# A change to a kernel

A Trainium2 kernel in Tile for eight cores. Each change is traced through the code before it is run; then its result is given, and at the end why.

## The inputs

From the reference program:

~~~python
D_MODEL = 1024
BATCH = 1
SEQ = 512
DEPTH = 1
N_HEADS = 8
HEAD_DIM = 64
ATTN_WIDTH = N_HEADS * HEAD_DIM
MOBA_BLOCK = 256
MOBA_TOPK = 3
Q_CHUNK = 128
SSM_GROUP = 16
SSM_GROUPS = 32
SSM_WIDTH = SSM_GROUP * SSM_GROUPS
SSM_STATE = 64
DT_MIN = 1e-3
DT_MAX = 1e-1
D_FF = 2816
EPS = 1e-6
IN_WIDTH = 3 * ATTN_WIDTH + SSM_WIDTH + 2 * D_MODEL
SPLIT_POINTS = (ATTN_WIDTH, 2 * ATTN_WIDTH, 3 * ATTN_WIDTH, 3 * ATTN_WIDTH + SSM_WIDTH,
                3 * ATTN_WIDTH + SSM_WIDTH + D_MODEL)
kernel_name = "hybrid_moba_s5_macaron"
_drawn_inputs = setup_float32
def setup_float32(seed: int = 0) -> dict:
    key = jax.random.key(0)
    ks = jax.random.split(key, 32)
    L = DEPTH
    f32 = jnp.float32
    def w(k, shape, fan_in):
        return jax.random.normal(k, shape, f32) * fan_in ** -0.5
    def gain(k, shape):
        return 1.0 + 0.02 * jax.random.normal(k, shape, f32)
    n = jnp.arange(SSM_STATE, dtype=f32)
    lam_re = -0.5 + 0.01 * jax.random.normal(ks[10], (L, SSM_GROUPS, SSM_STATE), f32)
    lam_im = math.pi * n + 0.01 * jax.random.normal(ks[11], (L, SSM_GROUPS, SSM_STATE), f32)
    log_dt = jax.random.uniform(ks[12], (L, SSM_GROUPS), f32, math.log(DT_MIN), math.log(DT_MAX))
    return {
        "x": jax.random.normal(ks[0], (BATCH, SEQ, D_MODEL), f32),
        "ffn1_norm": gain(ks[1], (L, D_MODEL)),
        "ffn1_w_gate": w(ks[2], (L, D_MODEL, D_FF), D_MODEL),
        "ffn1_w_up": w(ks[3], (L, D_MODEL, D_FF), D_MODEL),
        "ffn1_w_down": w(ks[4], (L, D_FF, D_MODEL), D_FF),
        "mix_norm": gain(ks[5], (L, D_MODEL)),
        "w_in": w(ks[6], (L, D_MODEL, IN_WIDTH), D_MODEL),
        "w_attn_up": w(ks[7], (L, ATTN_WIDTH, D_MODEL), ATTN_WIDTH),
        "ssm_lambda_re": lam_re,
        "ssm_lambda_im": lam_im,
        "ssm_log_dt": log_dt,
        "ssm_b_re": w(ks[13], (L, SSM_GROUPS, SSM_STATE, SSM_GROUP), 2 * SSM_GROUP),
        "ssm_b_im": w(ks[14], (L, SSM_GROUPS, SSM_STATE, SSM_GROUP), 2 * SSM_GROUP),
        "ssm_c_re": w(ks[15], (L, SSM_GROUPS, SSM_GROUP, SSM_STATE), 2 * SSM_STATE),
        "ssm_c_im": w(ks[16], (L, SSM_GROUPS, SSM_GROUP, SSM_STATE), 2 * SSM_STATE),
        "ssm_d": jax.random.normal(ks[17], (L, SSM_WIDTH), f32),
        "w_ssm_glu": w(ks[18], (L, SSM_WIDTH, 2 * D_MODEL), SSM_WIDTH),
        "w_out": w(ks[19], (L, D_MODEL, D_MODEL), D_MODEL),
        "ffn2_norm": gain(ks[20], (L, D_MODEL)),
        "ffn2_w_gate": w(ks[21], (L, D_MODEL, D_FF), D_MODEL),
        "ffn2_w_up": w(ks[22], (L, D_MODEL, D_FF), D_MODEL),
        "ffn2_w_down": w(ks[23], (L, D_FF, D_MODEL), D_FF),
        "final_norm": gain(ks[24], (D_MODEL,)),
    }
def setup_float32(seed=0):
    import zlib
    import numpy as np
    out = dict(_drawn_inputs(seed))
    spreads = {}
    factors = {'ffn1_norm': 6.06,
     'mix_norm': 8.0,
     'ssm_lambda_re': 64.0,
     'ssm_lambda_im': 42.76,
     'ssm_log_dt': 44.16,
     'ssm_b_re': 61.216,
     'ssm_b_im': 62.296,
     'ssm_c_re': 60.176,
     'ssm_c_im': 61.352,
     'ffn2_norm': 7.618,
     'final_norm': 8.142}
    for name, (base, spread) in spreads.items():
        noise = np.random.default_rng([zlib.crc32(name.encode()), seed]).standard_normal(out[name].shape)
        drawn = base * np.exp(spread * noise) if base else spread * noise
        out[name] = __import__('jax').numpy.asarray(drawn.astype(out[name].dtype))
    for name, factor in factors.items():
        out[name] = (out[name] * factor).astype(out[name].dtype)
    return out
def setup_inputs():
    return {k: jnp.asarray(v).astype(jnp.bfloat16) for k, v in setup_float32(0).items()}
~~~

## The kernel

This version passes the check below. Parts that the changes do not touch are left out, as marked.

~~~python
import math
import numpy as np
import ml_dtypes
import concourse.bass as bass
from concourse import mybir
from concourse.libnrt import CoreAddress, get_dma_mask_from_physical, logical_to_physical_core_id
ACT = mybir.ActivationFunctionType
ALU = mybir.AluOpType
AX = mybir.AxisListType
BF = mybir.dt.bfloat16
F32 = mybir.dt.float32
FH = mybir.dt.float16
XS = 1.0 / 16.0
AS = 1.0 / 32.0
GROUPS = [list(range(8))]
ALL8 = ("core_a", "core_b", "hbm")
EPS = 1e-6
FT = (128, 128, 96)
FO = (0, 128, 256)
PB = (0, 1, 6, 7)
def input_shard_spec():
    return {
# ... lines 23 to 37 left out
def kernel(tc, ins, outs):
# ... lines 39 to 59 left out
    with tc.tile_pool(name="wp", bufs=1) as wp, tc.tile_pool(name="sp", bufs=1) as sp, tc.tile_pool(
        name="wk", bufs=2
    ) as wk, tc.tile_pool(name="ps", bufs=1, space=bass.MemoryType.PSUM) as pp, tc.manual_schedule(
        engines={mybir.EngineType.PE, mybir.EngineType.DVE, mybir.EngineType.Activation, mybir.EngineType.SP}
    ):
        turn = [0, 0]
        def bank(n, shape, dtype=F32):
            return pp.tile(shape, dtype, name=f"bk{n}", tag=f"bk{n}")
        def psum(shape, dtype=F32):
            turn[0] += 1
            return bank((turn[0] - 1) % 6, shape, dtype)
        def psum2(shape, dtype=F32):
            turn[1] += 1
            return bank(6 + (turn[1] - 1) % 2, shape, dtype)
        I32 = mybir.dt.int32
        def rsqrt(o, v, shape, name):
            b = wk.tile(shape, I32, name=name + "b")
            yield nc.vector.tensor_scalar(b[:], v.bitcast(I32), 1, None, op0=ALU.logical_shift_right)
            yield nc.vector.tensor_scalar(o.bitcast(I32), b[:], -1.0, 1597463007.0, op0=ALU.mult, op1=ALU.add)
            a = wk.tile(shape, F32, name=name + "a")
            for _ in range(2):
                yield nc.vector.tensor_tensor(a[:], o, o, op=ALU.mult)
                yield nc.vector.scalar_tensor_tensor(a[:], a[:], -0.5, v, op0=ALU.mult, op1=ALU.mult)
                yield nc.vector.scalar_tensor_tensor(o, a[:], 1.5, o, op0=ALU.add, op1=ALU.mult)
        def interleave(*chains):
            live = [iter(c) for c in chains]
            while live:
                for c in list(live):
                    if next(c, live) is live:
                        live.remove(c)
        gn1_row = sp.tile([8, 128], BF, name="gn1_row")
        nc.scalar.dma_start(out=gn1_row[:], in_=ins["ffn1_norm"][0, :].rearrange("(k p) -> k p", p=128))
        zero = sp.tile([128, 512], BF, name="zero")
        nc.vector.memset(zero[:], 0.0)
        def keep_clock(n, ps_):
            for _ in range(n):
                nc.tensor.matmul(ps_[:], zero[:, 0:128], zero[:], start=True, stop=True)
        psz = psum([128, 512])
        keep_clock(5, psz)
        ident_t = sp.tile([128, 128], BF, name="ident_t")
        nc.gpsimd.memset(ident_t[:], 0.0)
        nc.gpsimd.affine_select(
            out=ident_t[:], in_=ident_t[:], compare_op=ALU.not_equal, fill=1.0, base=0, pattern=[[-1, 128]],
            channel_multiplier=1,
        )
        ident = ident_t[:]
        xr = sp.tile([128, 4, 1024], BF, name="xr", tag="t0")
        wg1 = wp.tile([128, 8, 352], BF, name="wg1", tag="wgt")
        wu1 = wp.tile([128, 8, 352], BF, name="wu1", tag="wut")
# ... lines 109 to 117 left out
        cf = sp.tile([128, 329], F32, name="cf")
        nc.sync.dma_start(out=cf[:], in_=cf_d[:, :])
        cbf = sp.tile([128, 384], BF, name="cbf")
        nc.sync.dma_start(out=cbf[:], in_=cbf_d[:, :])
        xo = sp.tile([64, 1024], BF, name="xo")
        nc.sync.dma_start(out=xo[:], in_=ins["x"][0, bass.ds(pid * 64, 64), :])
        wd1 = wp.tile([128, 3, 1024], BF, name="wd1")
        nc.sync.dma_start(out=wd1[:, 0:2, :], in_=ins["ffn1_w_down"][0, 0:256, :].rearrange("(k p) d -> p k d", p=128))
        nc.sync.dma_start(out=wd1[0:96, 2, :], in_=ins["ffn1_w_down"][0, 256:352, :])
        lam = sp.tile([128, 2, 3], BF, name="lam")
        ldv = ins["ssm_log_dt"][0].rearrange("(a b) -> b a", b=2)
        for b in range(2):
            nc.gpsimd.dma_start(out=lam[b * 64:(b + 1) * 64, :, 2:3], in_=ldv[b, :].partition_broadcast(64).unsqueeze(2))
        nc.gpsimd.dma_start(out=lam[:, :, 0:1], in_=ins["ssm_lambda_re"][0].rearrange("(a b) p -> (b p) a", b=2).unsqueeze(2))
        nc.gpsimd.dma_start(out=lam[:, :, 1:2], in_=ins["ssm_lambda_im"][0].rearrange("(a b) p -> (b p) a", b=2).unsqueeze(2))
        mask = cbf[:, 128:256]
        jd = cbf[:, 256:384]
# ... lines 135 to 138 left out
        gn_row = sp.tile([16, 128], BF, name="gn_row")
        for i, n in enumerate(("mix_norm", "ffn2_norm")):
            nc.sync.dma_start(out=gn_row[i * 8:(i + 1) * 8, :], in_=ins[n][0, :].rearrange("(k p) -> k p", p=128))
        warm = sp.tile([1, 8], F32, name="warm")
        nc.vector.memset(warm[:], 0.0)
        def act_table(func):
            nc.scalar.activation(out=warm[:], in_=warm[:], func=func)
        act_table(ACT.Exp)
        bld = sp.tile([128, 2, 2, 16], BF, name="bld")
        for i, n in enumerate(("ssm_b_re", "ssm_b_im")):
            nc.gpsimd.dma_start(out=bld[:, i, :, :], in_=ins[n][0].rearrange("(a b) p h -> (b p) a h", b=2))
        cld = sp.tile([32, 2, 128], BF, name="cld")
        for i, n in enumerate(("ssm_c_re", "ssm_c_im")):
            for a in range(2):
                nc.gpsimd.dma_start(
                    out=cld[a * 16:(a + 1) * 16, i, :].rearrange("h (b p) -> h b p", b=2),
                    in_=ins[n][0, 2 * a:2 * a + 2].rearrange("b h p -> h b p"),
                )
        dld = sp.tile([128, 4], BF, name="dld")
        dv = ins["ssm_d"][0].rearrange("(g h) -> h g", h=16)
        for l in range(8):
            nc.gpsimd.dma_start(out=dld[l * 16:(l + 1) * 16, :], in_=dv)
        wi = wp.tile([128, 8, 512], BF, name="wi")
        wiv = ins["w_in"][0].rearrange("(k p) f -> p k f", p=128)
# ... lines 163 to 168 left out
        qa = sp.tile([66, 512], FH, name="qa")
        ka = sp.tile([66, 512], FH, name="ka")
        nc.sync.dma_start(out=ka[64:66, :], in_=kb_d[bass.ds(pid, 1), 0:2, :].rearrange("o r s -> (o r) s"))
        nc.sync.dma_start(out=qa[64:66, :], in_=kb_d[0, 2:4, :])
        wau = wp.tile([128, 4, 1024], BF, name="wau")
        wgl = wp.tile([128, 4, 2048], BF, name="wgl")
# ... lines 175 to 179 left out
        wo = wp.tile([128, 8, 1024], BF, name="wo")
        wg2 = wp.tile([128, 8, 352], BF, name="wg2", tag="wgt")
        wu2 = wp.tile([128, 8, 352], BF, name="wu2", tag="wut")
        wd2 = wp.tile([128, 3, 1024], BF, name="wd2")
        identh = sp.tile([128, 128], FH, name="identh")
        nc.vector.tensor_copy(identh[:], ident)
        idxs = sp.tile([128, 128], BF, name="idxs")
        nc.vector.tensor_scalar(idxs[:], ident, XS, None, op0=ALU.mult)
        onesm = sp.tile([128, 128], BF, name="onesm")
        nc.vector.memset(onesm[:], 1.0 / 1024.0)
        selb = sp.tile([128, 4, 240], FH, name="selb")
        nc.gpsimd.memset(selb[:], 0.0)
        nc.gpsimd.affine_select(
            out=selb[64:128, :, 112:128], in_=selb[64:128, :, 112:128], compare_op=ALU.not_equal, fill=1.0,
            base=0, pattern=[[-16, 4], [-1, 16]], channel_multiplier=1,
        )
        sel2 = sp.tile([128, 8, 112], FH, name="sel2")
        nc.gpsimd.memset(sel2[:], 0.0)
        nc.gpsimd.affine_select(
            out=sel2[:, :, 48:64], in_=sel2[:, :, 48:64], compare_op=ALU.not_equal, fill=1.0,
            base=0, pattern=[[-16, 8], [-1, 16]], channel_multiplier=1,
        )
        pb = sp.tile([128, 2, 2, 240], FH, name="pb")
        nc.gpsimd.memset(pb[:], 0.0)
        gn = sp.tile([128, 24], F32, name="gn")
        g1x = sp.tile([128, 8], F32, name="g1x")
        ssx = sp.tile([128, 16], F32, name="ssx")
        rsx = sp.tile([128, 4], F32, name="rsx")
        hT = sp.tile([128, 8, 512], FH, name="hT", tag="t2")
        psgu = [psum([128, 512]) for _ in range(4)]
        pst = {}
        def xtrans(k):
            pst[k] = psum2([128, 512], BF)
            for t in range(4):
                nc.tensor.transpose(pst[k][:, t * 128:(t + 1) * 128], xr[:, t, k * 128:(k + 1) * 128], ident)
        def xsquares(q):
            for t in range(4):
                junk = wk.tile([128, 256], BF, name="junk")
                xv = xr[:, t, q * 256:(q + 1) * 256]
                acc = ssx[:, 4 * t + q:4 * t + q + 1]
                if t == 0 or (t == 1 and q < 3):
                    nc.scalar.activation(out=junk[:], in_=xv, func=ACT.Square, accum_out=acc)
                else:
                    nc.vector.scalar_tensor_tensor(junk[:], xv, 1.0, xv, op0=ALU.mult, op1=ALU.mult, accum_out=acc)
        def xquarter(q):
            for k in (2 * q, 2 * q + 1):
                xtrans(k)
            if q == 0:
                psg = psum([128, 8], BF)
                nc.tensor.transpose(psg[:], gn1_row[:], ident[0:8, 0:8])
                nc.vector.tensor_scalar(g1x[:], psg[:], XS, None, op0=ALU.mult)
            else:
                xsquares(q)
            k = 2 * q
            if q < 3:
                nc.vector.tensor_scalar(hT[:, k, :], pst[k][:], g1x[:, k:k + 1], None, op0=ALU.mult)
            else:
                nc.scalar.activation(out=hT[:, k, :], in_=pst[k][:], func=ACT.Copy, scale=g1x[:, k:k + 1])
            k += 1
# ... lines 239 to 241 left out
        def gu1(q, fs):
            for f in fs:
                for k in (2 * q, 2 * q + 1):
                    for i, w in enumerate((wg1, wu1)):
                        nc.tensor.matmul(
                            psgu[2 * f + i][0:FT[f], :], w[:, k, FO[f]:FO[f] + FT[f]], hT[:, k, :],
                            start=(k == 0), stop=(k == 7),
                        )
        lamf = sp.tile([128, 2, 3], F32, name="lamf")
        lr = lamf[:, :, 0]
        li = lamf[:, :, 1]
        dt = sp.tile([128, 2], F32, name="dt")
# ... lines 254 to 263 left out
        msx = sp.tile([128, 4], F32, name="msx")
        def rms0():
            yield nc.vector.tensor_reduce(
                out=msx[:], in_=ssx[:].rearrange("p (t h) -> p t h", h=4), axis=AX.X, op=ALU.add
            )
            yield nc.vector.tensor_scalar(
                msx[:], msx[:], XS * XS / 1024.0, EPS * XS * XS, op0=ALU.mult, op1=ALU.add
            )
            yield from rsqrt(rsx[:], msx[:], [128, 4], "rx")
        lrdt = sp.tile([128, 2], F32, name="lrdt")
        th = sp.tile([128, 2], F32, name="th")
        MAGIC = 12582912.0
        C1 = 6.28125
        C2 = 2 * math.pi - C1
        PI = 3.1415925
        def reduce_angle(ang, shape, name):
            n = wk.tile(shape, F32, name=name + "n")
            yield nc.vector.tensor_scalar(n[:], ang, 1.0 / (2 * math.pi), MAGIC, op0=ALU.mult, op1=ALU.add)
            yield nc.vector.tensor_scalar(n[:], n[:], -MAGIC, None, op0=ALU.add)
            yield nc.vector.scalar_tensor_tensor(ang, n[:], -C1, ang, op0=ALU.mult, op1=ALU.add)
            yield nc.vector.scalar_tensor_tensor(ang, n[:], -C2, ang, op0=ALU.mult, op1=ALU.add)
        sines = []
        def sincos(ang, shape, sin_out, cos_out, name):
            m = wk.tile(shape, F32, name=name + "m")
            m2 = wk.tile(shape, F32, name=name + "m2")
            yield nc.vector.tensor_scalar(m[:], ang, math.pi / 2, -2 * math.pi, op0=ALU.is_gt, op1=ALU.mult)
            yield nc.vector.tensor_scalar(m2[:], ang, PI, -PI, op0=ALU.min, op1=ALU.max)
            yield nc.vector.scalar_tensor_tensor(m[:], ang, math.pi / 2, m[:], op0=ALU.add, op1=ALU.add)
            yield nc.vector.tensor_scalar(m[:], m[:], PI, -PI, op0=ALU.min, op1=ALU.max)
            sines.append((sin_out, m2))
            sines.append((cos_out, m))
        def emit_sines():
            while sines:
                o, m = sines.pop(0)
                nc.scalar.activation(out=o, in_=m[:], func=ACT.Sin)
        sh9 = [128, 2, 9]
        mg = sp.tile(sh9, F32, name="mg")
        ph = sp.tile(sh9, F32, name="ph")
        den = sp.tile([128, 2], F32, name="den")
        tq = sp.tile([128, 2], F32, name="tq")
        ar = sp.tile(sh9, F32, name="ar")
        ai = sp.tile(sh9, F32, name="ai")
        rs0 = sp.tile([128, 512], F32, name="rs0")
        sh64 = [128, 2, 64]
        an64 = sp.tile(sh64, F32, name="an64")
        cosT = sp.tile(sh64, F32, name="cosT")
        sinT = sp.tile(sh64, F32, name="sinT")
        jb = jramp.unsqueeze(1).to_broadcast(sh9)
        def poles():
            yield nc.vector.tensor_tensor(den[:], lr, lr, op=ALU.mult)
            yield nc.vector.tensor_tensor(tq[:], li, li, op=ALU.mult)
            yield nc.vector.tensor_tensor(den[:], den[:], tq[:], op=ALU.add)
            yield nc.vector.tensor_tensor(th[:], li, dt[:], op=ALU.mult)
            yield nc.vector.tensor_tensor(lrdt[:], lr, dt[:], op=ALU.mult)
            yield nc.vector.tensor_tensor(ph[:], th[:].unsqueeze(2).to_broadcast(sh9), jb, op=ALU.mult)
            yield nc.vector.tensor_tensor(mg[:], lrdt[:].unsqueeze(2).to_broadcast(sh9), jb, op=ALU.mult)
            nc.scalar.activation(out=mg[:], in_=mg[:], func=ACT.Exp)
            act_table(ACT.Silu)
            yield nc.vector.reciprocal(den[:], den[:])
            yield from reduce_angle(ph[:], sh9, "r9")
            yield from sincos(ph[:], sh9, ai[:], ar[:], "s9")
        def phases():
            yield nc.vector.tensor_tensor(
                an64[:], ph[:, :, 8:9].to_broadcast(sh64), cramp.unsqueeze(1).to_broadcast(sh64), op=ALU.mult
            )
            yield from reduce_angle(an64[:], sh64, "r64")
            yield from sincos(an64[:], sh64, sinT[:], cosT[:], "s64")
        interleave(rms0(), poles())
        emit_sines()
        rsh = sp.tile([128, 4], FH, name="rsh")
        nc.vector.tensor_copy(rsh[:], rsx[:])
        psrb = psum([128, 512])
        for t in range(4):
            nc.tensor.matmul(
                psrb[:, t * 128:(t + 1) * 128], rsh[:, t:t + 1].to_broadcast([128, 128]), identh[:], start=True, stop=True
            )
        nc.scalar.copy(out=rs0[:], in_=psrb[:])
        gu1(3, (1,))
        def tail(wg, wu, rhs, pa, pb_):
            for k in range(8):
                for i, w in enumerate((wg, wu)):
                    for h in range(2):
                        nc.tensor.matmul(
                            pa[h * 64:h * 64 + 64, i, :], w[:, k, 256:320], rhs(k, h, 2),
                            start=(k == 0 and i == 0), stop=(k == 7), skip_group_check=True,
                        )
            for k in range(8):
                for i, w in enumerate((wg, wu)):
                    for q in range(4):
                        nc.tensor.matmul(
                            pb_[q * 32:q * 32 + 32, i, :], w[:, k, 320:352], rhs(k, q, 4),
                            start=(k == 0 and i == 0), stop=(k == 7), skip_group_check=True,
                        )
        rst = sp.tile([128, 384], F32, name="rst")
        def tail_scales(rs):
            for h in range(2):
                r = slice(h * 64, h * 64 + 64)
                nc.gpsimd.tensor_copy(rst[r, 0:256], rs[r, h * 256:h * 256 + 256])
            for q in range(4):
                r = slice(q * 32, q * 32 + 32)
                nc.gpsimd.tensor_copy(rst[r, 256:384], rs[r, q * 128:q * 128 + 128])
        def tail_glu(pa, pb_, o):
            for p, c0, n, parts in ((pa, 0, 256, 2), (pb_, 256, 128, 4)):
                r = rst[:, c0:c0 + n]
                tg = wk.tile([128, 512], F32, name="tg")
                nc.vector.tensor_tensor(tg[:, 0:n], p[:, 0, :], r, op=ALU.mult)
                sg = wk.tile([128, 512], FH, name="sg")
                nc.scalar.activation(out=sg[:, 0:n], in_=tg[:, 0:n], func=ACT.Silu)
                tu = wk.tile([128, 512], FH, name="tu", tag="tu")
                nc.vector.scalar_tensor_tensor(tu[:, 0:n], p[:, 1, :], AS, r, op0=ALU.mult, op1=ALU.mult)
                w = 128 // parts
                for i in range(parts):
                    src = slice(i * w, i * w + w)
                    dst = slice(0, 64) if parts == 2 else slice(64, 96)
                    nc.vector.tensor_tensor(
                        o(None, dst, i, parts), o(sg[:, 0:n], src, i, parts), o(tu[:, 0:n], src, i, parts), op=ALU.mult
                    )
        tail_scales(rs0)
        pta, ptb = psum2([128, 2, 256]), psum2([128, 2, 128])
        tail(wg1, wu1, lambda k, i, n: hT[:, k, i * 512 // n:(i + 1) * 512 // n], pta, ptb)
        act1 = sp.tile([128, 3, 512], FH, name="act1")
        def glu(n, pg, pu, rs, o):
            tg = wk.tile([128, 512], F32, name="tg")
            nc.vector.tensor_tensor(tg[0:n, :], pg[0:n, :], rs[0:n, :], op=ALU.mult)
            sg = wk.tile([128, 512], FH, name="sg")
            nc.scalar.activation(out=sg[0:n, :], in_=tg[0:n, :], func=ACT.Silu)
            tu = wk.tile([128, 512], FH, name="tu", tag="tu")
            nc.vector.scalar_tensor_tensor(tu[0:n, :], pu[0:n, :], AS, rs[0:n, :], op0=ALU.mult, op1=ALU.mult)
            return lambda: nc.vector.tensor_tensor(o(0), o(sg), o(tu), op=ALU.mult)
        nc.gpsimd.tensor_tensor(ar[:], ar[:], mg[:], op=ALU.mult)
        nc.gpsimd.tensor_tensor(ai[:], ai[:], mg[:], op=ALU.mult)
        nr = sp.tile([128, 2], F32, name="nr")
        t3 = sp.tile([128, 2], F32, name="t3")
        fr = sp.tile([128, 2], F32, name="fr")
        fi = sp.tile([128, 2], F32, name="fi")
        nc.gpsimd.tensor_scalar(nr[:], ar[:, :, 1], -1.0, None, op0=ALU.add)
        nc.gpsimd.tensor_tensor(fr[:], nr[:], lr, op=ALU.mult)
        nc.gpsimd.tensor_tensor(tq[:], ai[:, :, 1], li, op=ALU.mult)
        nc.gpsimd.tensor_tensor(fi[:], ai[:, :, 1], lr, op=ALU.mult)
        nc.gpsimd.tensor_tensor(t3[:], nr[:], li, op=ALU.mult)
        nc.gpsimd.tensor_tensor(fr[:], fr[:], tq[:], op=ALU.add)
        nc.gpsimd.tensor_tensor(fi[:], fi[:], t3[:], op=ALU.subtract)
        nc.gpsimd.tensor_tensor(fr[:], fr[:], den[:], op=ALU.mult)
        nc.gpsimd.tensor_tensor(fi[:], fi[:], den[:], op=ALU.mult)
        def run(chain):
            interleave(chain)
        def cmul(V, o_r, o_i, xr_, xi_, yr_, yi_, shape, name, neg=None):
            a1 = sp.tile(shape, F32, name="cm1" + name, tag="cm1" + name)
            a2 = sp.tile(shape, F32, name="cm2" + name, tag="cm2" + name)
            yield V.tensor_tensor(a1[:], xr_, yr_, op=ALU.mult)
            yield V.tensor_tensor(a2[:], xi_, yi_, op=ALU.mult)
            yield V.tensor_tensor(o_r, a1[:], a2[:], op=ALU.subtract)
            a3 = sp.tile(shape, F32, name="cm3" + name, tag="cm3" + name)
            a4 = sp.tile(shape, F32, name="cm4" + name, tag="cm4" + name)
            yr_, yi_ = neg or (yr_, yi_)
            yield V.tensor_tensor(a3[:], xr_, yi_, op=ALU.mult)
            yield V.tensor_tensor(a4[:], xi_, yr_, op=ALU.mult)
            yield V.tensor_tensor(o_i, a3[:], a4[:], op=ALU.add)
        bb = sp.tile([128, 2, 2, 16], F32, name="bb")
        sh16 = [128, 2, 16]
        run(cmul(
            nc.gpsimd, bb[:, 0], bb[:, 1], fr[:].unsqueeze(2).to_broadcast(sh16), fi[:].unsqueeze(2).to_broadcast(sh16),
            bld[:, 0], bld[:, 1], sh16, "bb",
        ))
        for i in range(2):
            nc.gpsimd.tensor_copy(pb[:, :, i, 112:128], bb[:, i])
        fin_ = []
        for f in range(2):
            fin_.append(glu(128, psgu[2 * f], psgu[2 * f + 1], rs0, lambda v, f=f: act1[:, f, :] if v == 0 else v[:]))
        for q in fin_:
            q()
        tail_glu(pta, ptb, lambda v, r, i, n: act1[r, 2, i * 512 // n:(i + 1) * 512 // n] if v is None else v[r, :])
        psg2 = psum([128, 16], BF)
        nc.tensor.transpose(psg2[:], gn_row[:], ident[0:16, 0:16])
        nc.scalar.copy(out=gn[:, 8:24], in_=psg2[:])
        psc = psum([128, 2, 32], BF)
        for i in range(2):
            nc.tensor.transpose(psc[:, i, :], cld[:, i, :], ident[0:32, 0:32])
        cc_ = sp.tile([128, 2, 2, 16], F32, name="cc_")
        nc.scalar.copy(out=cc_[:].rearrange("p i a h -> p (i a h)"), in_=psc[:].rearrange("p i x -> p (i x)"))
        ccn = sp.tile([128, 2, 2, 16], F32, name="ccn")
        nc.scalar.mul(ccn[:], cc_[:], -1.0)
        pso = psum([128, 8, 64], BF)
        for k in range(8):
            nc.tensor.transpose(pso[:, k, :], xo[:, k * 128:(k + 1) * 128], ident[0:64, 0:64])
        xoT = sp.tile([128, 8, 64], BF, name="xoT")
        nc.scalar.copy(out=xoT[:], in_=pso[:])
        dec = sp.tile([128, 2, 2, 64], F32, name="dec")
        for a in range(2):
            nc.vector.tensor_copy(dec[:, a], mg[:, a:a + 1, 8:9].to_broadcast([128, 2, 64]))
        nc.vector.memset(dec[:, :, :, 0:1], 0.0)
        ab = [sp.tile([128, 2, 8, 16], FH, name=f"ab{a}") for a in range(2)]
        ca = [sp.tile([128, 2, 9, 16], FH, name=f"ca{a}") for a in range(2)]
        s8 = [128, 8, 16]
        s9 = [128, 9, 16]
        def ab_chain(V, a):
            return cmul(
                V, ab[a][:, 0], ab[a][:, 1],
                ar[:, a, 0:8].unsqueeze(2).to_broadcast(s8), ai[:, a, 0:8].unsqueeze(2).to_broadcast(s8),
                bb[:, 0, a].unsqueeze(1).to_broadcast(s8), bb[:, 1, a].unsqueeze(1).to_broadcast(s8), s8, "ab",
            )
        def ca_chain(a):
            return cmul(
                nc.vector, ca[a][:, 0], ca[a][:, 1],
                ar[:, a, :].unsqueeze(2).to_broadcast(s9), ai[:, a, :].unsqueeze(2).to_broadcast(s9),
                cc_[:, 0, a].unsqueeze(1).to_broadcast(s9), cc_[:, 1, a].unsqueeze(1).to_broadcast(s9), s9, f"ca{a}",
                neg=(ccn[:, 0, a].unsqueeze(1).to_broadcast(s9), ccn[:, 1, a].unsqueeze(1).to_broadcast(s9)),
            )
        for a in range(2):
            run(ab_chain(nc.gpsimd, a))
        interleave(ca_chain(0), phases())
        interleave(ca_chain(1))
        ys1 = [sp.tile([128, 8, 128], FH, name=f"ys1_{i}", tag=f"ys{i}") for i in range(4)]
        yr1 = [sp.tile([128, 8, 128], FH, name=f"yr1_{i}", tag=f"yr{i}") for i in range(4)]
        x1s = sp.tile([128, 8, 64], FH, name="x1s")
        x1g = [sp.tile([128, 128], FH, name=f"x1g_{i}") for i in range(4)]
        x1T = sp.tile([128, 4, 8, 128], FH, name="x1T", tag="t1")
        rs1 = sp.tile([128, 64], FH, name="rs1")
        rsa = sp.tile([128, 8, 64], FH, name="rsa")
        for hf in range(2):
            psd = [(psum2 if hf == 1 and dl < 2 else psum)([128, 512]) for dl in range(4)]
            for fs in (((0, 1), (2,)), ((0, 1, 2),))[hf]:
                for dl in range(4):
                    d0 = (hf * 4 + dl) * 128
                    for f in fs:
                        nc.tensor.matmul(
                            psd[dl][:], wd1[0:FT[f], f, d0:d0 + 128], act1[0:FT[f], f, :], start=(f == 0), stop=(f == 2)
                        )
            for dl in range(4):
                o = ys1[hf * 2 + dl // 2][:, :, (dl % 2) * 64:(dl % 2 + 1) * 64]
                i_ = psd[dl][:].rearrange("p (s r) -> p s r", s=8)
                if hf == 1 and dl == 2:
                    nc.vector.tensor_copy(o, i_)
                else:
                    nc.scalar.copy(out=o, in_=i_)
            if hf == 1:
                emit_sines()
                act_table(ACT.Sqrt)
        dcol = sp.tile([128, 4], F32, name="dcol")
        jdh = sp.tile([128, 128], FH, name="jdh")
        diagd = sp.tile([128, 4, 128], FH, name="diagd")
        nc.vector.tensor_copy(dcol[:], dld[:])
        nc.vector.tensor_copy(jdh[:], jd)
        def make_diagd(a):
            for g in (2 * a, 2 * a + 1):
                nc.vector.tensor_scalar(diagd[:, g, :], ident, dcol[:, g:g + 1], None, op0=ALU.mult)
        make_diagd(0)
        with tc.collective(replica_groups=GROUPS, shared_outs=[y[:] for y in yr1] + [x1T[:], rsa[:]], sems=9) as cc:
            for pc in range(4):
                inc = cc.remote_dma_broadcast_einops(
                    yr1[pc][:], ys1[pc][:], remote_sem=cc.sems[pc], rearrange="R p S f -> S p R f"
                )
                cc.wait_inc(cc.sems[pc], inc, acquire=[yr1[pc][:]])
            win = sp.tile([128, 2, 2, 128], FH, name="win")
            tsb = sp.tile([128, 4, 128], FH, name="tsb")
            def win_mats():
                psw = bank(7, [128, 4, 128], FH)
                for a in range(2):
                    for i in range(2):
                        nc.tensor.transpose(psw[:, a * 2 + i, :], ab[a][:, i].rearrange("p j h -> p (j h)"), identh[:])
                return lambda: nc.scalar.copy(
                    out=win[:].rearrange("p a i x -> p (a i x)"), in_=psw[:].rearrange("p y x -> p (y x)")
                )
            def t_mats(a, banks):
                pstt = [bank(n, [128, 128]) for n in banks]
                n = 0
                for l in range(8):
                    w0 = 112 - 16 * (7 - l)
                    for i in range(2):
                        for b in range(2):
                            if n == 0:
                                nc.tensor.matmul(pstt[b][:], diagd[:, 2 * a + b, :], jdh[:], start=True, stop=False)
                            nc.tensor.matmul(
                                pstt[b][:, l * 16:128], pb[b * 64:(b + 1) * 64, a, i, w0:w0 + 128],
                                ca[a][b * 64:(b + 1) * 64, i, 0:8 - l, :].rearrange("p j h -> p (j h)"),
                                start=False, stop=(n == 15),
                            )
                        n += 1
                def evac():
                    for b in range(2):
                        nc.scalar.copy(out=tsb[:, 2 * a + b, :], in_=pstt[b][:])
                return evac
            pss = bank(6, [128, 64])
            sqs = []
            def sqmm(ps_, pc):
                for dl in range(2):
                    nc.tensor.matmul(
                        ps_[:], onesm[:], sqs[pc][:, dl * 64:(dl + 1) * 64], start=(pc == 0 and dl == 0), stop=(pc == 3 and dl == 1)
                    )
            x1v = {}
            def x1sum(pc):
                psx = bank(2 + pc, [128, 128])
                nc.tensor.matmul(
                    psx[:], idxs[:], xoT[:, pc * 2:pc * 2 + 2, :].rearrange("p k r -> p (k r)"), start=True, stop=False
                )
                for r in range(8):
                    nc.tensor.matmul(psx[:], identh[:], yr1[pc][:, r, :], start=False, stop=(r == 7))
                p3 = psx[:].rearrange("p (k r) -> p k r", k=2)
                nc.vector.tensor_tensor(
                    x1g[pc][:].rearrange("p (k r) -> p k r", k=2), p3,
                    gn[:, 8 + pc * 2:10 + pc * 2].unsqueeze(2).to_broadcast([128, 2, 64]), op=ALU.mult,
                )
                sq = sp.tile([128, 128], BF, name=f"sq{pc}")
# ... lines 567 to 583 left out
            def proj(pc, qs):
                for q in qs:
                    c = (1, 0, 2, 3)[q]
                    if pc == 0:
                        psp[q] = bank(PB[q], [128, 512])
                    for dl in range(2):
                        k = pc * 2 + dl
                        nc.tensor.matmul(
                            psp[q][:], wi[:, k, c * 128:(c + 1) * 128], x1T[:, pc, :, dl * 64:(dl + 1) * 64],
                            start=(k == 0), stop=(k == 7),
                        )
# ... lines 595 to 597 left out
            epst = sp.tile([128, 1], F32, name="epst")
            nc.gpsimd.memset(epst[:], EPS * XS * XS)
            ss1 = sp.tile([128, 64], F32, name="ss1")
            nc.scalar.activation(out=ss1[:], in_=pss[:], func=ACT.Sqrt, bias=epst[:])
# ... lines 602 to 613 left out
        gate = sp.tile([1, 224], F32, name="gate")
# ... lines 615 to 621 left out
        vu = sp.tile([128, 512], FH, name="vu")
# ... lines 623 to 625 left out
        gts = [sp.tile([128, 512], FH, name=f"gts{i}") for i in range(2)]
        gtm = [wk.tile([128, 512], FH, name="tu", tag="tu") for _ in range(2)]
        psV = [bank(2 + i, [128, 2, 64]) for i in range(2)]
        for b in range(2):
            for l in range(8):
                for a in range(2):
                    w0 = 112 - 16 * (7 - l)
                    r = slice(64 + 32 * a, 96 + 32 * a)
                    nc.tensor.matmul(
                        psV[a][:, b, :], selb[r, 2 * a + b, w0:w0 + 128], vu[r, l:512:8], start=(l == 0), stop=(l == 7)
                    )
        vsb = sp.tile([128, 4, 64], FH, name="vsb")
        for a in range(2):
            nc.scalar.copy(out=vsb[:, 2 * a:2 * a + 2, :], in_=psV[a][:])
        cats = sp.tile([128, 512], FH, name="cats")
        cata = sp.tile([64, 512], FH, name="cata")
# ... lines 642 to 647 left out
        SB = ((1, 0), (1, 128), (0, 0), (5, 0))
        def scores(t):
            kk = (t + 1) * 128
            if t == 0:
                bk = sb
            else:
                bk = bank(SB[t][0], [128, 512])
            psS[t] = bk[:, SB[t][1]:SB[t][1] + kk]
            nc.tensor.matmul(psS[t], qa[:, t * 128:(t + 1) * 128], ka[:, 0:kk], start=True, stop=False)
            nc.tensor.matmul(psS[t][:, kk - 128:kk], ident, mask, start=False, stop=True)
            return bk
        def rowmax(t, eng=nc.vector):
            kk = (t + 1) * 128
            nm[t] = sp.tile([128, 1], F32, name=f"nm{t}")
            nc.vector.tensor_reduce(out=nm[t][:], in_=psS[t], axis=AX.X, op=ALU.max, negate=True)
        def expo(t):
            kk = (t + 1) * 128
            pt[t] = sp.tile([128, 512], FH, name=f"pt{t}")
            rsum[t] = sp.tile([128, 1], F32, name=f"rsum{t}")
            nc.scalar.activation(out=pt[t][:, 0:kk], in_=psS[t], func=ACT.Exp, bias=nm[t][:], accum_out=rsum[t][:])
        def diag(t, eng=nc.vector):
            dg[t] = sp.tile([128, 128], FH, name=f"dg{t}")
            nc.vector.reciprocal(rsum[t][:], rsum[t][:])
            eng.tensor_scalar(dg[t][:], ident, rsum[t][:], None, op0=ALU.mult)
        ptt = {}
        def ptrans(t, bk, c0=0):
            ptt[t] = bk[:, c0:c0 + (t + 1) * 128]
            for j in range(t + 1):
                nc.tensor.matmul(
                    ptt[t][:, j * 128:(j + 1) * 128], pt[t][:, j * 128:(j + 1) * 128], dg[t][:], start=True, stop=True
                )
        def pevac(t, copy):
            pts[t] = sp.tile([128, 512], FH, name=f"pts{t}")
            copy(out=pts[t][:, 0:(t + 1) * 128], in_=ptt[t])
        def pv(t):
            for j in range(t + 1):
                nc.tensor.matmul(
                    pso2[t // 2][:, t % 2 * 128:(t % 2 + 1) * 128], vs[:, j, :], pts[t][:, j * 128:(j + 1) * 128], start=(j == 0), stop=(j == t)
                )
        gto = sp.tile([128, 2, 8, 64], FH, name="gto")
        cato = sp.tile([128, 2, 4, 64], FH, name="cato")
        def up(ps_, w_, off, i, ms):
            for m in ms:
                for b in range(4):
                    nc.tensor.matmul(
                        ps_[:, m - ms[0], :], w_[:, b, off + m * 128:off + (m + 1) * 128], cato[:, i, b, :],
                        start=(b == 0), stop=(b == 3),
                    )
        sh4 = [128, 2, 2, 64]
        z1 = sp.tile(sh4, FH, name="z1")
        z2 = sp.tile(sh4, FH, name="z2")
        zz = sp.tile(sh4, FH, name="zz")
        gg = sp.tile(sh4, FH, name="gg")
        st = sp.tile(sh4, FH, name="st")
        fl = "p a i c -> p (a i c)"
        cosb = cosT[:].unsqueeze(2).to_broadcast(sh4)
        sinb = sinT[:].unsqueeze(2).to_broadcast(sh4)
        proj(0, (3,))
        psX = bank(4, [128, 2, 2, 64])
        for g in range(4):
            a, b = g // 2, g % 2
            for i in range(2):
                nc.tensor.matmul(
                    psX[b * 64:(b + 1) * 64, a, i, :], win[:, a, i, b * 64:(b + 1) * 64], vsb[:, g, :], start=True, stop=True
                )
        nc.vector.tensor_tensor(z1[:], psX[:], cosb, op=ALU.mult)
# ... lines 714 to 730 left out
        for g in range(4):
            nc.tensor.matmul(
                psY[g % 2][:, g // 2, :], tsb[:, g, :], vsb[:, g, :], start=(g < 2), stop=False, skip_group_check=True
            )
        psv = bank(2, [128, 4, 64], FH)
        for j in range(4):
            nc.tensor.transpose(psv[:, j, :], vu[0:64, j * 128:(j + 1) * 128], identh[0:64, 0:64])
        vs = sp.tile([128, 4, 64], FH, name="vs")
        nc.scalar.copy(out=vs[:], in_=psv[:])
        proj(1, (3,))
        for a in range(2):
            for i in range(2):
                for b in range(2):
                    nc.tensor.matmul(
                        psY[b][:, a, 1:64], ca[a][b * 64:(b + 1) * 64, i, 1:9, :].rearrange("p j h -> p (j h)"),
                        st[b * 64:(b + 1) * 64, a, i, 0:63], start=False, stop=(i == 1), skip_group_check=True,
                    )
        for t in (3, 2, 1, 0):
            rowmax(t)
        yg = sp.tile([128, 4, 64], FH, name="yg")
# ... lines 751 to 755 left out
        for l in range(4):
            for g in range(4):
                for h in range(2):
                    w0 = 48 - 16 * g
                    r = slice(h * 64, h * 64 + 64)
                    nc.tensor.matmul(
                        psU[h][64:128, l, :], sel2[r, h * 4 + l, w0:w0 + 64], yg[r, g, :], start=(g == 0), stop=(g == 3)
                    )
        proj(3, (3,))
        with tc.collective(replica_groups=GROUPS, shared_outs=[gto[:], cato[:]], sems=4) as cc:
            def gate_out(i):
                inc = cc.remote_dma_broadcast_einops(
                    gto[:, i], gts[i][:], remote_sem=cc.sems[i], rearrange="R p (S f) -> S p R f", sizes={"S": 8}
                )
                cc.wait_inc(cc.sems[i], inc, acquire=[gto[:, i]])
            def cat_out(i):
                inc = cc.remote_dma_broadcast_einops(
                    cato[:, i], cats[64:128, :] if i else cata[:], remote_sem=cc.sems[2 + i],
                    rearrange="R (b p) (S f) -> S (R p) b f", sizes={"S": 8, "b": 4},
                )
                cc.wait_inc(cc.sems[2 + i], inc, acquire=[cato[:, i]])
# ... lines 777 to 791 left out
            ptrans(0, pt01, 256)
            pevac(3, nc.scalar.copy)
            pevac(2, nc.scalar.copy)
            pevac(1, nc.vector.tensor_copy)
            pevac(0, nc.vector.tensor_copy)
# ... lines 797 to 802 left out
            nc.vector.tensor_copy(cata[:, 0:256], pso2[0][:])
            nc.scalar.copy(out=cata[:, 256:512], in_=pso2[1][:])
            cat_out(0)
            nc.vector.tensor_tensor(gtm[0][:], psp[2][:], rsaf, op=ALU.mult)
            nc.scalar.activation(out=gts[0][:], in_=gtm[0][:], func=ACT.Tanh, scale=0.5)
            gate_out(0)
        def step(n, src):
            nc.sync.dma_start(out=gate[0:1, 32 * n:32 * n + 32], in_=src.bitcast(F32))
        g2v = ins["ffn2_w_gate"][0].rearrange("(k p) f -> p k f", p=128)
        u2v = ins["ffn2_w_up"][0].rearrange("(k p) f -> p k f", p=128)
        def load2(h):
            nc.sync.dma_start(out=wg2[:, h * 2:h * 2 + 2, :], in_=g2v[:, h * 2:h * 2 + 2, :])
            nc.sync.dma_start(out=wu2[:, h * 2:h * 2 + 2, :], in_=u2v[:, h * 2:h * 2 + 2, :])
# ... lines 816 to 827 left out
        tG = sp.tile([128, 8, 64], FH, name="tG")
        m1 = sp.tile([128, 8, 64], FH, name="m1")
        m2 = sp.tile([128, 8, 64], FH, name="m2")
        mg2 = sp.tile([128, 8, 64], FH, name="mg2")
        psW = [bank(i, [128, 2, 64]) for i in (1, 3, 6, 2)]
        def wout(pc, ks):
            for k in ks:
                for m in range(2):
                    nc.tensor.matmul(
                        psW[pc][:, m, :], wo[:, k, (pc * 2 + m) * 128:(pc * 2 + m + 1) * 128], mg2[:, k, :],
                        start=(k == 0 and m == 0), stop=(k == 7), skip_group_check=True,
                    )
        halves = [(h, slice(h * 4, h * 4 + 4), range(h * 4, h * 4 + 4)) for h in range(2)]
        for h, hs, ms in halves:
            up(psG[h], wgl, 1024, 1, ms)
# ... lines 843 to 857 left out
        x2s = sp.tile([128, 8, 64], FH, name="x2s")
        x2g = [sp.tile([128, 128], FH, name=f"x2g_{i}") for i in range(4)]
        x2T = sp.tile([128, 4, 8, 128], FH, name="x2T", tag="t2")
        rs2 = sp.tile([128, 64], F32, name="rs2")
        rsb = sp.tile([128, 8, 64], F32, name="rsb")
        pss2 = psum2([128, 64])
        sqs = []
        for pc in range(4):
# ... lines 866 to 868 left out
            nc.vector.tensor_tensor(
                x2g[pc][:].rearrange("p (k r) -> p k r", k=2), x2p,
                gn[:, 16 + pc * 2:18 + pc * 2].unsqueeze(2).to_broadcast([128, 2, 64]), op=ALU.mult,
            )
            sq = sp.tile([128, 128], BF, name=f"sqb{pc}")
# ... lines 874 to 876 left out
        rrow = sp.tile([64, 1024], FH, name="rrow")
        resid = sp.tile([128, 2, 256], FH, name="resid")
        psz2 = bank(0, [128, 512])
        keep_clock(2, psz2)
        for k in range(4):
            nc.tensor.transpose(psR[:, k, :], x2s[:, k, :], identh[:])
        keep_clock(1, psz2)
        for k in range(4, 8):
            nc.tensor.transpose(psR[:, k, :], x2s[:, k, :], identh[:])
        for pc in range(4):
            sqmm(pss2, pc)
        ss2 = sp.tile([128, 64], F32, name="ss2")
# ... lines 889 to 903 left out
        fina = sp.tile([128, 2, 8, 256], BF, name="fina", tag="t1")
# ... lines 905 to 907 left out
        def gu2(f, ks):
            for k in ks:
                for i, w in enumerate((wg2, wu2)):
                    nc.tensor.matmul(
                        psgu[2 * f + i][0:FT[f], :], w[:, k, FO[f]:FO[f] + FT[f]],
                        x2T[:, k // 2, :, (k % 2) * 64:(k % 2 + 1) * 64], start=(k == 0), stop=(k == 7),
                    )
# ... lines 915 to 923 left out
        act2 = sp.tile([128, 3, 512], FH, name="act2")
        gu2(0, range(4, 8))
        gu2(1, range(4, 8))
        tail_scales(rsbf)
        tail(wg2, wu2, lambda k, i, n: x2T[:, k // 2, i * 8 // n:(i + 1) * 8 // n, (k % 2) * 64:(k % 2 + 1) * 64], pta, ptb)
        for f in range(2):
            n = FT[f]
            glu(n, psgu[2 * f], psgu[2 * f + 1], rsbf, lambda v: (
                act2[0:n, f, :].rearrange("p (t s i) -> p s t i", t=4, s=8) if v == 0
                else v[0:n, :].rearrange("p (s t i) -> p s t i", s=8, t=4)
            ))()
        tail_glu(pta, ptb, lambda v, r, i, n: (
            act2[r, 2, :].rearrange("p (t s i) -> p s t i", t=4, s=8)[:, i * 8 // n:(i + 1) * 8 // n] if v is None
            else v[r, :].rearrange("p (s t i) -> p s t i", t=4, i=16)
        ))
        gfin = sp.tile([128, 256], BF, name="gfin")
        for j in range(4):
            nc.sync.dma_start(out=gfin[j::4, :], in_=ins["final_norm"][j * 256:(j + 1) * 256].partition_broadcast(32))
        ys2 = [sp.tile([128, 1024], FH, name=f"ys2_{i}", tag=f"ys{i}") for i in range(4)]
        yr2 = sp.tile([128, 2, 8, 256], FH, name="yr2", tag="t0")
        fin = sp.tile([128, 2, 256], BF, name="fin")
        def half(tile, t):
            return tile[(t % 2) * 64:(t % 2) * 64 + 64, t // 2]
        def down(t, fs, psd):
            for f in fs:
                for dh in range(2):
                    nc.tensor.matmul(
                        psd[dh][:], act2[0:FT[f], f, t * 128:(t + 1) * 128], wd2[0:FT[f], f, dh * 512:(dh + 1) * 512],
                        start=(f == 0), stop=(f == 2),
                    )
        def evac(t, psd):
            nc.vector.tensor_copy(ys2[t][:, 0:512], psd[0][:])
            nc.scalar.copy(out=ys2[t][:, 512:1024], in_=psd[1][:])
        pid_all = nc.partition_id()
        act_table(ACT.Sqrt)
        DB = ((3, 6), (0, 1), (2, 4), (5, 7))
# ... lines 960 to 976 left out
        ssf = sp.tile([128, 4], F32, name="ssf")
        msf = sp.tile([128, 4], F32, name="msf")
        rsf = sp.tile([128, 4], F32, name="rsf")
        pieces = ((slice(0, 128), 0), (slice(0, 64), 1), (slice(64, 128), 1))
        psf = [bank(n, [128, 256]) for n in (3, 6, 0)]
        def fin_add(n, rs):
            bs, c = pieces[n]
            for r in rs:
                nc.tensor.matmul(
                    psf[n][bs, :], identh[bs, bs], yr2[bs, c, r, :] if r < 8 else resid[bs, c, :],
                    start=(r == 8), stop=(r == 7),
                )
        def fin_square(n):
            bs, c = pieces[n]
            sqf = wk.tile([128, 256], BF, name="sqf")
            nc.scalar.activation(out=sqf[bs, :], in_=psf[n][bs, :], func=ACT.Square, accum_out=ssf[bs, n:n + 1])
        def fin_norm(n):
            bs, c = pieces[n]
            psn = bank((1, 2, 4)[n], [128, 1])
            nc.tensor.matmul(psn[bs, :], pairm[bs, bs], ssf[bs, n:n + 1], start=True, stop=True)
            nc.scalar.activation(out=msf[bs, n:n + 1], in_=psn[bs, :], func=ACT.Sqrt, bias=epst[bs, :])
            nc.vector.reciprocal(rsf[bs, n:n + 1], msf[bs, n:n + 1])
            nc.vector.scalar_tensor_tensor(
                fin[bs, c, :], psf[n][bs, :], rsf[bs, n:n + 1], gfin[bs, :], op0=ALU.mult, op1=ALU.mult
            )
# ... lines 1002 to 1030 left out
~~~

## The check

Each version is built for the chip and then run in the instruction-level simulator with its race detector on. The run must end, and the outputs must be finite and agree with the reference within bounds. A version can fail by a data race, a semaphore race, a deadlock, NaN or inf, wrong values, a read of memory that it has not written, or a refusal by the build. The simulator fills memory that was never written with NaN and refuses most reads of bytes that still belong to an earlier tile. Tile gives a tile its slot at its first write; tiles of one tag take their slots in the order in which the code first writes them, while other ready work may be reordered; a deadlock over slots is found when the kernel is built.

## Change 1, to the kernel above

~~~diff
--- before.py
+++ after.py
@@ -337,7 +337,16 @@
             nc.tensor.matmul(
                 psrb[:, t * 128:(t + 1) * 128], rsh[:, t:t + 1].to_broadcast([128, 128]), identh[:], start=True, stop=True
             )
+        rst = sp.tile([128, 384], F32, name="rst")
+        psrt = psum([128, 384])
+        for t in range(4):
+            for r, n in ((slice(64 * (t // 2), 64 * (t // 2) + 64), t % 2 * 128), (slice(32 * t, 32 * t + 32), 256)):
+                nc.tensor.matmul(
+                    psrt[r, n:n + 128], rsh[:, t:t + 1].to_broadcast([128, r.stop - r.start]), identh[:], start=True, stop=True,
+                    skip_group_check=True,
+                )
         nc.scalar.copy(out=rs0[:], in_=psrb[:])
+        nc.scalar.copy(out=rst[:], in_=psrt[:])
         gu1(3, (1,))
         def tail(wg, wu, rhs, pa, pb_):
             for k in range(8):
@@ -354,7 +363,6 @@
                             pb_[q * 32:q * 32 + 32, i, :], w[:, k, 320:352], rhs(k, q, 4),
                             start=(k == 0 and i == 0), stop=(k == 7), skip_group_check=True,
                         )
-        rst = sp.tile([128, 384], F32, name="rst")
         def tail_scales(rs):
             for h in range(2):
                 r = slice(h * 64, h * 64 + 64)
@@ -378,7 +386,6 @@
                     nc.vector.tensor_tensor(
                         o(None, dst, i, parts), o(sg[:, 0:n], src, i, parts), o(tu[:, 0:n], src, i, parts), op=ALU.mult
                     )
-        tail_scales(rs0)
         pta, ptb = psum2([128, 2, 256]), psum2([128, 2, 128])
         tail(wg1, wu1, lambda k, i, n: hT[:, k, i * 512 // n:(i + 1) * 512 // n], pta, ptb)
         act1 = sp.tile([128, 3, 512], FH, name="act1")
@@ -469,10 +476,9 @@
                 cc_[:, 0, a].unsqueeze(1).to_broadcast(s9), cc_[:, 1, a].unsqueeze(1).to_broadcast(s9), s9, f"ca{a}",
                 neg=(ccn[:, 0, a].unsqueeze(1).to_broadcast(s9), ccn[:, 1, a].unsqueeze(1).to_broadcast(s9)),
             )
-        for a in range(2):
-            run(ab_chain(nc.gpsimd, a))
+        run(ab_chain(nc.gpsimd, 0))
         interleave(ca_chain(0), phases())
-        interleave(ca_chain(1))
+        interleave(ca_chain(1), ab_chain(nc.vector, 1))
         ys1 = [sp.tile([128, 8, 128], FH, name=f"ys1_{i}", tag=f"ys{i}") for i in range(4)]
         yr1 = [sp.tile([128, 8, 128], FH, name=f"yr1_{i}", tag=f"yr{i}") for i in range(4)]
         x1s = sp.tile([128, 8, 64], FH, name="x1s")
@@ -492,10 +498,7 @@
             for dl in range(4):
                 o = ys1[hf * 2 + dl // 2][:, :, (dl % 2) * 64:(dl % 2 + 1) * 64]
                 i_ = psd[dl][:].rearrange("p (s r) -> p s r", s=8)
-                if hf == 1 and dl == 2:
-                    nc.vector.tensor_copy(o, i_)
-                else:
-                    nc.scalar.copy(out=o, in_=i_)
+                nc.scalar.copy(out=o, in_=i_)
             if hf == 1:
                 emit_sines()
                 act_table(ACT.Sqrt)
~~~

### Trace

**Step 1. Hunks in order.**
- Hunk 1: `rst` is created earlier. New `psrt = psum([128, 384])` takes the next place in the six-bank rotation; eight matmuls fill it and a ScalarE copy evacuates it to `rst`.
- Hunk 2: the old creation of `rst` goes.
- Hunk 3: the call `tail_scales(rs0)` goes; `tail_scales(rsbf)` stays for the second FFN.
- Hunk 4: `ab_chain` for a=1 moves from GpSimd to VectorE, interleaved with `ca_chain(1)`; tags `cm1ab` to `cm4ab`.
- Hunk 5: the copy of `psd[2]` in the second half moves from VectorE to ScalarE.

**Step 2. Which bank does `psrt` take?** The printed `psum` calls in order are `psz` 0, `psgu` 1, 2, 3, 4, `psg` 5, `psrb` 6 mod 6 = 0. So `psrt` is 7 mod 6 = 1, the bank of `psgu[0]`. Could unseen calls in the partly omitted `xquarter` or lines 254 to 263 shift this? If they put `psrb` in banks 1 to 4, `psrb` would wait for a gate or up tile that glu reads only with `rs0`, which itself comes from `psrb`; the earlier version would then be stuck. The printed count is therefore the consistent one: bank 1.

**Step 3. Is `psgu[0]` still live, and does that close a cycle?** It is live: `nc.vector.tensor_tensor(tg[0:n, :], pg[0:n, :], rs[0:n, :], op=ALU.mult)` for f=0 stands much later in the code. With one slot for tag `bk1`, the first `psrt` matmul must wait for that read. Each edge:
- PE at `psrt` waits for VectorE's f=0 `tg`.
- `tg` needs `psgu[0]` complete. Only `gu1(3, (1,))` is printed after `psrt`, and every line from there to glu is printed without another gu1 call. The f=0 share of q=3 must lie before `psrb`, so it does not sit behind the blocked matmul.
- `tg` needs `rs0`, from `nc.scalar.copy(out=rs0[:], in_=psrb[:])`. That copy needs only `psrb`, which precedes `psrt` on PE; on ScalarE it precedes the `rst` copy.
- VectorE work between `rsh` and this `tg`: none. `tail`, `tail_scales` and `tail_glu` are only definitions there, and the pole arithmetic after them is on GpSimd.
- The `tg` SBUF slot is the first of two.

So the chain is `psrb`, `rs0`, `tg` f=0, release, `psrt`, `rst`. No edge returns.

**Step 4. The next trips behind the stall.** After `psrt`, PE runs `gu1(3, (1,))`, which completes `psgu[2]` and `psgu[3]`. ScalarE's f=0 Silu stands behind the `rst` copy, which needs only `psrt`. VectorE's f=0 `tu` reads `psgu[1]` and `rs0`, then f=1 waits for `gu1(3, (1,))`. The final products wait for the Silus. `tail_glu` reads `rst` last. All advances. The residual doubt is a scheduler that places work of the listed engines in one common program order: then `psrt` would precede the `tg` that frees its slot, a build deadlock. Nothing printed states such a joint order; separate engine queues with per-engine order avoid it.

**Step 5. Values of `psrt`.** A matmul gives `lhsT.T @ rhs`; with column t of `rsh` broadcast and an identity, out[m, n] = rsh[n, t].
- t=0: rows 0:64, columns 0:128; rows 0:32, columns 256:384.
- t=1: rows 0:64, columns 128:256; rows 32:64, columns 256:384.
- t=2: rows 64:128, columns 0:128; rows 64:96, columns 256:384.
- t=3: rows 64:128, columns 128:256; rows 96:128, columns 256:384.

The removed copies placed `rs[r, h*256:...]` in rows of half h and `rs[r, q*128:...]` in rows of quarter q: the same map. All 128 × 384 cells are written, so no NaN fill survives.

**Step 6. Do the repeated starts damage earlier columns?** Every matmul has `start=True`. The Trainium skill's PSUM page states that `first_mm` clears the bits of the bank's quadrants but not the data. No matmul here accumulates, so each column keeps its value. Outputs start at partitions 0, 32, 64 or 96, widths 32 or 64, and a row is 1536 of 2048 bytes. All use K=128, hence no different row tiles writing one bank. ScalarE reads fp32 PSUM only after its writers.

**Step 7. Later writer of `rst`.** `tail_scales(rsbf)` still writes the same tile on GpSimd before the second `tail_glu`; the reads by the first `tail_glu` are tracked accesses of that tile, so the write waits. The name is bound before both uses.

**Step 8. The shifted rotation.** Now `psg2` is bank 2, `psc` 3, `pso` 4, the first half's `psd` 5, 0, 1, 2, the second half's last two 3 and 4. The displaced tiles are `psgu[1]`, `psgu[2]`, `psgu[3]`, `psg`, `psrb`, `psrt`, `psg2`, `psc`, `pso`. Each has all its readers earlier in the code than the new first write: the glus precede `psg2`, and the ScalarE copies and VectorE's read of `psg` into `g1x` precede the down loop. Banks 6 and 7 use the other counter. Explicit `bank(2 + pc)` tiles in the partly omitted `x1sum` come after the `psd` copies. Any further `psum` call in omitted lines would move by one; this cannot be settled here. The printed late code names banks by number.

**Step 9. `ab_chain(nc.vector, 1)`.** Operands `ar`, `ai`, `bb` are SBUF fp32, outputs fp16 in `ab[1]`, start partition 0 throughout, so the Trainium skill's hang condition of two SBUF inputs in different quadrants is absent. `cm1ab` has one slot: VectorE waits until GpSimd's a=0 subtraction has read it; `cm3ab` and `cm4ab` likewise until the add. GpSimd's a=0 chain needs `ar`, `ai` and `bb`, none produced by VectorE after this point. Within the interleave each tag is taken once, and the `ca1` tags differ, so it cannot block itself. `win_mats` and its PE transposes of `ab[1]` follow the writes as tracked reads.

**Step 10. The moved copy.** For hf=1, dl=2 the output is `ys1[3][:, :, 0:64]`, dl=3 gives columns 64:128. ScalarE reads fp32 PSUM and writes fp16 SBUF. `emit_sines()` still follows in ScalarE order; its inputs come from `phases()`, already on VectorE, which needs none of these copies. Closed.

**Step 11. Weighing.** The riskiest new access is the first `psrt` write into the slot of live `psgu[0]`. It closes because the only reader, f=0 `tg`, needs `rs0`, whose copy depends on `psrb` alone. It costs a PE stall, not a cycle. The layout is identical and the moved chain has ordered slots. The remaining risk is a slot deadlock, from a joint scheduling order or an unseen `psum` call. The forecast is a pass with moderate confidence.

Verdict before the run: it passes the check (chance of passing: 62 in 100).

### Result

The version passed the check.

## Why change 1 passed

A near version deadlocked:

~~~text
concourse.bass_interp.DeadlockException: Deadlock detected!
Tile cm1ca1_638 (needed by I-640, InstTensorTensor from kernel.py::420) is waiting for a slot of tag 'cm1ca1' (without tag= or offset=, a tile's tag is its name) of pool 'sp' (bufs=1); all of that tag's slots are held by cm1ca1_635.
If the tiles on a line above must be live at the same time, raise bufs= for their tag or give some of them another tag.
Core 0, ins I-641, InstTensorTensor from kernel.py::421 deadlocked waiting for instruction I-640, InstTensorTensor from kernel.py::420 to start in instruction I-641
[cut]
~~~

From that version to this one:

~~~diff
--- before.py
+++ after.py
@@ -468,5 +468,5 @@
                 V, ab[a][:, 0], ab[a][:, 1],
                 ar[:, a, 0:8].unsqueeze(2).to_broadcast(s8), ai[:, a, 0:8].unsqueeze(2).to_broadcast(s8),
-                bb[:, 0, a].unsqueeze(1).to_broadcast(s8), bb[:, 1, a].unsqueeze(1).to_broadcast(s8), s8, f"ca{a}",
+                bb[:, 0, a].unsqueeze(1).to_broadcast(s8), bb[:, 1, a].unsqueeze(1).to_broadcast(s8), s8, "ab",
             )
         def ca_chain(a):
~~~

The easiest place to break is `interleave(ca_chain(1), ab_chain(nc.vector, 1))`. Both chains run `cmul` on VectorE, and `interleave` takes one instruction from each in turn. Each `cmul` allocates `cm1` to `cm4` plus its suffix from `sp`, which has `bufs=1`. In this version `ab_chain` passes `"ab"` and `ca_chain(1)` passes `f"ca{a}"`, so the second multiply emitted takes tag `cm1ab`, while `cm1ca1` is held by the first.

The near version gave `ab_chain` the suffix `f"ca{a}"`, so both asked for `cm1ca1`. Its message says that `cm1ca1_638`, needed by I-640, waits for the slot held by `cm1ca1_635`. That slot comes free only after the other chain's `tensor_tensor(o_r, a1[:], a2[:], op=ALU.subtract)`, which the interleave issues later on VectorE. I-641 waits for I-640 to start; likely it is `ca_chain(1)`'s second multiply, which that subtraction needs. The cycle follows from the code's order and slot count; the message names the slot.

The remaining sharing of `"ab"`, between a=0 on GpSimd and a=1 on VectorE, only makes VectorE wait for a chain that needs nothing from VectorE afterwards.

`psrt` also holds: by the printed count it waits for `psgu[0]`, whose reader needs `rs0`, made from `psrb` before it.

On a chip. No chip run of this version is shown, and a pass in the simulator leaves that open.

The trace in hindsight. Step 9 decided it: each tag is taken once in the interleave and "the `ca1` tags differ", which is the line the near version broke. Step 11 ranked `psrt` as riskier, but its chain through `rs0` also closes.

Step 8 is false in "The printed late code names banks by number": `pss2 = psum2([128, 64])` uses the second counter. The change adds no `psum2` call, so that rotation is unmoved. Step 3 is also false in calling `tail` only a definition between `rsh` and the f=0 `tg`: `tail(wg1, wu1, ...)` is called there, but it issues only PE matmuls, so its finding of no VectorE work stands.

Steps 2, 3 and 8 lean on left-out lines, partly in `xquarter`, for the bank count and for where the f=0 share of q=3 stands. The pass settles that neither the joint-order doubt of step 4 nor an unseen `psum` call deadlocks this version. The bank numbers given for `psrt` and the later tiles remain the printed count.

To carry over. When two generator chains are interleaved on one engine whose order `tc.manual_schedule` fixes, check that no temporary tag with one slot is shared by both, since the second chain's first write can stand ahead of the read that frees it.
